# A change to a kernel

A Trainium2 kernel in Tile. Each change is traced through the code before it is run; then its result is given, and at the end why.

## The inputs

From the reference program:

~~~python
D_MODEL = 1024
BATCH = 1
SEQ = 1024
DEPTH = 2
CHUNK = 64
Q_BLOCK = 128
N_MIXERS = 2
EPS = 1e-6
A_HEADS = 8
A_LAT = 128
IDX_HEADS = 8
IDX_DIM = 64
TOPK_MAX = 256
A_Q_COLS = A_HEADS * A_LAT
A_IN_COLS = A_Q_COLS + A_LAT + IDX_HEADS * IDX_DIM + IDX_DIM + IDX_HEADS
B_HEADS = D_MODEL // 256
B_DK = D_MODEL // B_HEADS
B_DV = 2 * B_DK
B_IN_COLS = 2 * D_MODEL + 2 * (B_HEADS * B_DV)
ROPE_BASE = 10000.0
D_FF = 2816
CONV_W = 3
N_A = (DEPTH + N_MIXERS - 1) // N_MIXERS
N_B = DEPTH // N_MIXERS
kernel_name = 'hybrid_dsa_retention_convffn'
_drawn_inputs = setup_inputs
def setup_inputs(seed: int = 0) -> dict:
    key = jax.random.key(seed)
    ks = jax.random.split(key, 16)
    def nrm(k, shape, scale):
        return jax.random.normal(k, shape, jnp.float32) * scale
    return {
        'x': nrm(ks[0], (BATCH, SEQ, D_MODEL), 1.0),
        'norm_mix_g': 1.0 + nrm(ks[1], (DEPTH, D_MODEL), 0.02),
        'norm_ffn_g': 1.0 + nrm(ks[2], (DEPTH, D_MODEL), 0.02),
        'a_w_in': nrm(ks[3], (N_A, D_MODEL, A_IN_COLS), D_MODEL ** -0.5),
        'a_q_g': 1.0 + nrm(ks[4], (N_A, A_LAT), 0.02),
        'a_k_g': 1.0 + nrm(ks[5], (N_A, A_LAT), 0.02),
        'a_iq_g': 1.0 + nrm(ks[6], (N_A, IDX_DIM), 0.02),
        'a_ik_g': 1.0 + nrm(ks[7], (N_A, IDX_DIM), 0.02),
        'a_w_out': nrm(ks[8], (N_A, A_Q_COLS, D_MODEL), A_Q_COLS ** -0.5),
        'b_w_in': nrm(ks[9], (N_B, D_MODEL, B_IN_COLS), D_MODEL ** -0.5),
        'b_out_g': 1.0 + nrm(ks[10], (N_B, B_HEADS * B_DV), 0.02),
        'b_w_out': nrm(ks[11], (N_B, B_HEADS * B_DV, D_MODEL), (B_HEADS * B_DV) ** -0.5),
        'f_w_up': nrm(ks[12], (DEPTH, D_MODEL, 2 * D_FF), D_MODEL ** -0.5),
        'f_conv_w': nrm(ks[13], (DEPTH, CONV_W, 2 * D_FF), CONV_W ** -0.5),
        'f_conv_b': nrm(ks[14], (DEPTH, 2 * D_FF), 0.01),
        'f_w_down': nrm(ks[15], (DEPTH, D_FF, D_MODEL), D_FF ** -0.5),
    }
def setup_inputs(seed=0):
    import zlib
    import numpy as np
    out = dict(_drawn_inputs(seed))
    spreads = {}
    factors = {'a_q_g': 8.0,
     'a_k_g': 8.0,
     'a_iq_g': 3.569,
     'a_ik_g': 3.693,
     'b_out_g': 5.844,
     'f_conv_b': 4.841}
    for name, (base, spread) in spreads.items():
        noise = np.random.default_rng([zlib.crc32(name.encode()), seed]).standard_normal(out[name].shape)
        drawn = base * np.exp(spread * noise) if base else spread * noise
        out[name] = __import__('jax').numpy.asarray(drawn.astype(out[name].dtype))
    for name, factor in factors.items():
        out[name] = (out[name] * factor).astype(out[name].dtype)
    return out
~~~

## The kernel

This version passes the check below. Parts that the changes do not touch are left out, as marked.

~~~python
import numpy as np
from contextlib import ExitStack
from concourse import mybir
import concourse.bass as bass
F32 = mybir.dt.float32
F32R = mybir.dt.float32r
F16 = mybir.dt.float16
I32 = mybir.dt.int32
AF = mybir.ActivationFunctionType
ALU = mybir.AluOpType
PSUM = bass.MemoryType.PSUM
DRAM = bass.MemoryType.DRAM
D = 1024
T = 1024
H = 512
# ... lines 16 to 19 left out
TOPK = 256
INADM = -3.0e38
MASKED = -1.0e30
C_GMIX = 0
C_GFFN = 16
# ... lines 25 to 36 left out
AHEAD = 10
LAG = 3
IDX_FROM = 3
class Prog:
    def __init__(self, tc, ins, out):
        self.tc, self.nc, self.ins, self.out = tc, tc.nc, ins, out
    def plan_weights(self, phases):
        i = self.ins
        seq = []
        for ph, a in phases:
            if ph == "inproj":
                seq.append((i["wa_kw"], 576, False))
                seq += [(i["wa_in"][c], 1024, a == 1) for c in [8, 9, 10, 11, 12] + list(range(8))]
# ... lines 50 to 56 stand in the diff
                        seq += [(i["wb_qk"][n * 4 + c], 1024, False) for c in range(4)]
                        seq += [(i["wb_vg"][n, 0, kk], 1024, False) for kk in range(4)]
                    seq += [(i["wb_vg"][n, 1, kk], 1024, False) for kk in range(4)]
                    if n < 3:
                        seq += [(i["wb_qk"][(n + 1) * 4 + c], 1024, False) for c in range(4)]
                        seq += [(i["wb_vg"][n + 1, 0, kk], 1024, False) for kk in range(4)]
                    seq += [(i["wb_out"][n, mm], 1024, False) for mm in range(4)]
        self.wseq, self.wready, self.wpos = seq, [], 0
    def wprep(self):
        src, n, on_pool = self.wseq[len(self.wready)]
        nc = self.nc
        raw = self.wp.tile([128, 1024], F32, tag="raw", bufs=2, name="wraw")
        hi = self.wp.tile([128, 1024], F32R, tag="whi", bufs=3, name="whi")
        lo = self.wp.tile([128, 1024], F32R, tag="wlo", bufs=3, name="wlo")
        nc.sync.dma_start(raw[:, :n], src)
        nc.scalar.activation(hi[:, :n], raw[:, :n], AF.Copy)
        eng = nc.gpsimd if on_pool else nc.vector
        eng.tensor_tensor(lo[:, :n], raw[:, :n], hi[:, :n].bitcast(F32), ALU.subtract)
        self.wready.append((hi, lo))
    def prefetch(self, n):
        while len(self.wready) < n:
            self.wprep()
    def weight(self, ahead=2):
        i = self.wpos
        self.wpos += 1
        while len(self.wready) < min(i + 1 + ahead, len(self.wseq)):
            self.wprep()
        r = self.wready[i]
        self.wready[i] = None
        return r
    def bank(self):
        return self.pp.tile([128, 512], F32, tag="b", name="bank")
    def tmp(self, dt=F32):
        return self.tp.tile([128, 512], dt, tag="t2", name="t2")
    def small(self, n, dt=F32):
        return self.sp.tile([128, n], dt, tag=f"s{n}", bufs=6 if n <= 8 else 2, name=f"s{n}")
    def col(self, c):
        return self.cols[:, c:c + 1]
    def kc(self, c, n=1):
        return self.kon[:, c:c + n]
    def mm3(self, ps, ah, al, bh, bl, first, last):
        mm = self.nc.tensor.matmul
        mm(ps, ah, bh, start=first, stop=False)
        mm(ps, ah, bl, start=False, stop=False)
        mm(ps, al, bh, start=False, stop=last)
    def split_psum(self, hi, lo, ps, scale=None):
        nc = self.nc
        if scale is None:
            i = nc.scalar.activation(hi, ps, AF.Copy)
            j = nc.vector.tensor_tensor(lo, ps, hi.bitcast(F32), ALU.subtract)
        else:
            i = nc.scalar.activation(hi, ps, AF.Copy, scale=scale)
            j = nc.vector.scalar_tensor_tensor(lo, ps, scale, hi.bitcast(F32), op0=ALU.mult, op1=ALU.subtract)
# ... lines 110 to 112 left out
    def bcast(self, r, cols):
        ps = self.bank()
        for j, c in enumerate(cols):
# ... lines 116 to 118 left out
    def gain_split(self, x, gc, slots=None):
# ... lines 120 to 122 left out
        def chunk(k):
            return self.split_psum(hh[:, k], hl[:, k], x[:, k], self.col(gc + k))
        return hh, hl, chunk
    def all_chunks(self, x, gc, slots=None):
        hh, hl, chunk = self.gain_split(x, gc, slots)
        for k in range(8):
            chunk(k)
        return hh, hl
    def square_sum(self, x, k):
        nc = self.nc
        if k == 0:
            self.acc = self.tp.tile([128, 512], F32, tag="acc", bufs=1, name="acc")
            nc.scalar.activation(self.acc, x[:, k], AF.Square)
        else:
            sq = self.tmp()
# ... lines 138 to 149 left out
    def load_x(self, half, pool, tag, between=lambda k: None):
# ... lines 151 to 156 left out
    def later(self, lag, fn):
        self.pend.append((self.nproj + lag, fn))
    def flush(self, upto=None):
        while self.pend and (upto is None or self.pend[0][0] <= upto):
            self.pend.pop(0)[1]()
    def proj_T(self, hh, hl, t0=0, w=None):
        wh, wl = w or self.weight()
        ps = self.bank()
# ... lines 165 to 170 left out
    def in_proj(self, half, hh, hl, steps, also=lambda j, q, qs: None):
        nc = self.nc
        st = lambda i: self.tok[half][i]
        mm = nc.tensor.matmul
        s0 = half * H
        ea = lambda i: self.sel[:, 10 * i:10 * i + 10]
        def sums(ps, e, parts, first, last):
            for i, p in enumerate(parts):
                mm(ps, e, p, start=first and i == 0, stop=last and i == 1)
        def squares(ps):
            n, w = ps.shape
            sq, hi, lo = self.tmp()[:n, :w], self.tmp(F32R)[:n, :w], self.tmp(F32R)[:n, :w]
            nc.scalar.activation(sq, ps, AF.Square)
            nc.scalar.activation(hi, sq, AF.Copy)
            nc.gpsimd.tensor_tensor(lo, sq, hi.bitcast(F32), ALU.subtract)
            return hi, lo
        kct = self.k4.tile([128, 2, 512], F32, tag="k4", name="kct")
# ... lines 188 to 193 left out
        nc.scalar.activation(kt[:72], pk[:72], AF.Copy)
        sqk = squares(pk[:64])
        steps((0, 10)[half])
        pc = self.proj_T(hh, hl)
        nc.scalar.activation(ct, pc, AF.Copy)
# ... lines 199 to 201 left out
        if half == 0:
            self.later(1, lambda: self.mean_square(0))
        self.later(1, lambda: sums(pms[:10], ea(1), sqc, False, False))
        steps((0, 10)[half])
        q0 = 256 if half == 0 else 0
        qs = (self.ogp, self.hp)[half].tile([128, 8, H - q0], F32R, tag=("og", "h")[half], name="qs")
        for j in range(4):
            pq = self.proj_T(hh, hl, q0)
            sq = squares(pq[:, q0:])
            self.later(1, lambda j=j, sq=sq: sums(pms[:10, q0:], ea(2 + j), sq, False, j == 3))
            th, tl = self.tmp(F32R), self.tmp(F32R)
            self.split_psum(th[:, q0:], tl[:, q0:], pq[:, q0:], self.col(C_GQI))
# ... lines 214 to 220 stand in the diff
        def rms():
            pr, pw = self.bank(), self.bank()
            for j in range(4):
                nc.tensor.transpose(pr[:, j * 10:(j + 1) * 10], ms[:10, j * 128:(j + 1) * 128],
                                    self.ident[:10, :10])
                nc.tensor.transpose(pw[:, j * 8:(j + 1) * 8], kt[64:72, j * 128:(j + 1) * 128],
                                    self.ident[64:72, 64:72])
            v = self.small(40)
            vbc = v.rearrange("p (c b) -> p b c", b=4)
            nc.vector.tensor_tensor(vbc, self.kc(K_EPSA, 40).rearrange("p (b c) -> p b c", c=10),
                                    st(0).unsqueeze(2).to_broadcast([128, 4, 10]), ALU.mult)
# ... lines 232 to 234 left out
            nc.vector.scalar_tensor_tensor(
                self.wr[:, half * 4:half * 4 + 4], r[:, 8:].rearrange("p (c b) -> p b c", b=4), 8.0 ** -0.5,
                pw[:, :32].rearrange("p (b c) -> p b c", c=8), op0=ALU.mult, op1=ALU.mult)
            wr = self.wr[:, half * 4:half * 4 + 4]
            nc.vector.tensor_tensor(wr, wr, st(1).unsqueeze(2).to_broadcast([128, 4, 8]), ALU.mult)
        def idx_keys():
            bc = self.bcast(r, range(4))
            t = self.tmp()
            nc.vector.scalar_tensor_tensor(t[:64], kt[:64], self.cols[:64, C_GKI:C_GKI + 1], bc[:64],
                                           op0=ALU.mult, op1=ALU.mult)
            kh, kl = self.KH[:, s0:s0 + H], self.KL[:, s0:s0 + H]
            nc.scalar.activation(kh[:64], t[:64], AF.Copy)
# ... lines 247 to 249 left out
        def keys():
            bc = self.bcast(r, range(4, 8))
            t = self.tmp()
            nc.vector.scalar_tensor_tensor(t, ct, self.col(C_GK), bc, op0=ALU.mult, op1=ALU.mult)
            nc.scalar.activation(self.kTh[:, s0:s0 + H], t, AF.Copy)
            nc.vector.tensor_tensor(self.kTl[:, s0:s0 + H], t, self.kTh[:, s0:s0 + H].bitcast(F32), ALU.subtract)
            pv = self.bank()
            for j in range(4):
                nc.tensor.transpose(pv[:, j * 128:(j + 1) * 128], ct[:, j * 128:(j + 1) * 128], self.ident)
            for j in range(4):
                o = s0 + j * 128
                self.split_psum(self.cSh[:, o:o + 128], self.cSl[:, o:o + 128], pv[:, j * 128:(j + 1) * 128],
# ... lines 262 to 268 stand in the diff
        for j in range(8):
            pq = self.proj_T(hh, hl)
            steps((2, 6)[half])
            also(j, q, qs)
            sq = squares(pq)
            nc.scalar.activation(q[:, j], pq, AF.Copy, scale=self.col(C_GQ))
            def ssq(j=j, sq=sq):
                if j == 0:
                    pmq.append(self.bank())
                sums(pmq[0][:8], self.sel[:, 60 + 8 * j:68 + 8 * j], sq, j == 0, j == 7)
            self.later(1, ssq)
        def rms_q_copy():
            pmq.append(self.tmp())
            nc.scalar.activation(pmq[1][:8], pmq[0][:8], AF.Copy)
        def rms_q():
            ms = pmq[1]
            pr = self.bank()
            for j in range(4):
                nc.tensor.transpose(pr[:, j * 8:(j + 1) * 8], ms[:8, j * 128:(j + 1) * 128], self.ident[:8, :8])
            v = self.small(32)
            nc.vector.scalar_tensor_tensor(v.rearrange("p (b c) -> p b c", c=8),
                                           st(0).unsqueeze(2).to_broadcast([128, 4, 8]), 128 * EPS,
                                           pr[:, :32].rearrange("p (b c) -> p b c", c=8),
                                           op0=ALU.mult, op1=ALU.add)
            self.rsqrt(self.sq[:, half * 4:half * 4 + 4].rearrange("p b c -> p (b c)"), v, 32)
        self.later(1, rms_q_copy)
        self.later(2, rms_q)
        return q, qs
    @staticmethod
    def segs(L):
        if L <= 512:
            return [(0, L)]
        a = 512 if L - 512 >= 256 else 384
        return [(0, a), (a, L - a)]
    def indexer(self, b, qs, t0, masks):
        nc = self.nc
        L = 128 * (b + 1)
        o = 128 * ((b * (b + 1) - 6) // 2)
        masks[b] = sc = self.sc[:, o:o + L]
        for h in range(8):
            for (o, n) in self.segs(L):
                ps = self.bank()
                nc.tensor.matmul(ps[:, :n], qs[:, h, t0:t0 + 128], self.KH[:, o:o + n], start=True, stop=False)
                nc.tensor.matmul(ps[:, :n], qs[:, h, t0:t0 + 128], self.KL[:, o:o + n], start=False, stop=True)
                rl = self.tmp()
                nc.scalar.activation(rl[:, :n], ps[:, :n], AF.Relu)
                w = self.wr[:, b, h:h + 1]
                if h == 0:
                    nc.vector.tensor_scalar(sc[:, o:o + n], rl[:, :n], w, None, op0=ALU.mult)
                else:
                    nc.vector.scalar_tensor_tensor(sc[:, o:o + n], rl[:, :n], w, sc[:, o:o + n],
                                                   op0=ALU.mult, op1=ALU.add)
# ... lines 321 to 376 stand in the diff
        if g == 0:
            t0 = (b % 4) * 128
            qh = self.k4.tile([128, 8, 128], F32R, tag="k4", name="qh")
            ql = self.k4.tile([128, 8, 128], F32R, tag="k4", name="ql")
            qb = q[:, :, t0:t0 + 128]
            nc.scalar.activation(qh, qb, AF.Copy)
            nc.gpsimd.tensor_tensor(ql, qb, qh.bitcast(F32), ALU.subtract)
            self.qhl = (qh, ql)
        qh, ql = self.qhl
# ... lines 386 to 422 stand in the diff
        po = self.bank()
        def values(j, th, tl):
            self.mm3(po, self.cSh[:, j * 128:(j + 1) * 128], self.cSl[:, j * 128:(j + 1) * 128], th, tl,
                     j == 0, j == nk - 1)
        last = []
        for j in range(nk):
            pt = self.bank()
            for i in range(4):
                nc.tensor.transpose(pt[:, i * 128:(i + 1) * 128], lg[:, i, j * 128:(j + 1) * 128], self.ident)
            th, tl = self.tmp(F32R), self.tmp(F32R)
            self.split_psum(th, tl, pt)
            if len(last) == LAG:
                values(*last.pop(0))
            last.append((j, th, tl))
            yield
        for w in last:
            values(*w)
        pov = po.rearrange("p (h t) -> p h t", t=128)
        self.split_psum(oth[:, 4 * g:4 * g + 4, t0:t0 + 128], otl[:, 4 * g:4 * g + 4, t0:t0 + 128], pov)
        yield
    def out_proj(self, half, oth, otl, also=lambda m: None):
        nc = self.nc
        x = self.load_x(half, self.xp, "x")
        for m in range(8):
            ps = self.proj_T(oth, otl)
            nc.vector.tensor_tensor(x[:, m], x[:, m], ps, ALU.add)
            self.square_sum(x, m)
            nc.sync.dma_start(self.xd[0][half][m], x[:, m])
            also(m)
        return x
    def rotary(self, hh, hl, oh, ol, keep=None):
# ... lines 454 to 457 left out
        for d, (a, b, op) in enumerate(((p0, p1, ALU.subtract), (p1, p0, ALU.add))):
            u, v = keep[:, d] if keep is not None else self.tmp(), self.tmp()
            nc.vector.tensor_tensor(u, a, cos, ALU.mult)
            nc.vector.tensor_tensor(v, b, sin, ALU.mult)
            nc.vector.tensor_tensor(u, u, v, op)
            nc.scalar.activation(oh[:, d], u, AF.Copy)
            nc.vector.tensor_tensor(ol[:, d], u, oh[:, d].bitcast(F32), ALU.subtract)
    def tok_proj(self, hh, hl):
        ps = [self.bank() for _ in range(4)]
        for kk in range(4):
            wh, wl = self.weight()
            for j in range(4):
                for k2 in range(2):
                    k = kk * 2 + k2
                    w_h, w_l = wh[:, k2 * 512:(k2 + 1) * 512], wl[:, k2 * 512:(k2 + 1) * 512]
                    a, b = hh[:, k, j * 128:(j + 1) * 128], hl[:, k, j * 128:(j + 1) * 128]
                    self.mm3(ps[j], a, b, w_h, w_l, k == 0, k == 7)
        return ps
    def retention(self, half, x, h=None, then=None, also=lambda n: None):
        nc = self.nc
        hh, hl = h or self.all_chunks(x, C_GMIX + 8)
        kz = self.stat.tile([128, 4, 4], F32, tag="kz", name="kz")
        kn = self.stat.tile([128, 4, 4], F32, tag="kn", name="kn")
        ke = self.stat.tile([128, 4, 4], F32, tag="ke", name="ke")
        tok = lambda i: self.tok[half][i]
        def scales():
            r2 = self.small(4)
            nc.vector.tensor_tensor(r2, tok(1), tok(1), ALU.mult)
            for dst, c, w in ((kn, K_A, r2), (kz, K_Z, r2), (ke, K_EG, tok(0))):
                nc.vector.tensor_tensor(dst, self.kc(c, 16).rearrange("p (n j) -> p n j", j=4),
                                        w.unsqueeze(1).to_broadcast([128, 4, 4]), ALU.mult)
        self.later(2, scales)
        self.cs = self.l1.tile([128, 2, 512], F32, tag="cs", name="cs")
        nc.sync.dma_start(self.cs, self.ins["cossin"][half])
        def qk_proj(n):
            qh = self.l1.tile([128, 2, 512], F32R, tag="qh", name="qh1")
            ql = self.l1.tile([128, 2, 512], F32R, tag="ql", name="ql1")
            self.rotary(hh, hl, qh, ql)
            kh = self.l1.tile([128, 2, 512], F32R, tag="kh", name="kh1")
            kl = self.l1.tile([128, 2, 512], F32R, tag="kl", name="kl1")
            kf = self.l1.tile([128, 2, 512], F32, tag="kf", name="kf") if half == 0 else None
            self.rotary(hh, hl, kh, kl, kf)
            return qh, ql, kh, kl, kf
        def v_proj():
            v = self.ogp.tile([128, 2, 4, 512], F32R, tag="og", name="v")
            for j, ps in enumerate(self.tok_proj(hh, hl)):
                self.split_psum(v[:, 0, j], v[:, 1, j], ps)
            return v[:, 0], v[:, 1]
        nxt = qk_proj(0)
        nxtv = v_proj()
        for n in range(4):
            qh, ql, kh, kl, kf = nxt
            vh, vl = nxtv
            sT = []
            for i in range(4):
# ... lines 513 to 519 left out
                sh = self.l1.tile([128, 512 - 128 * i], F32R, tag=f"th{i}", name=f"sTh{i}")
                sl = self.l1.tile([128, 512 - 128 * i], F32R, tag=f"tl{i}", name=f"sTl{i}")
                a = kn[:, n, i:i + 1]
                t = self.tmp()
                nc.vector.scalar_tensor_tensor(t[:, :128], ps[:, o:o + 128], a, self.kc(K_CAUS, 128),
                                               op0=ALU.mult, op1=ALU.mult)
                nc.scalar.activation(sh[:, :128], t[:, :128], AF.Copy)
# ... lines 527 to 544 left out
            for j in range(4):
# ... lines 546 to 555 left out
                sq = self.tmp()
                ss = self.small(1)
                nc.scalar.activation(sq, ps, AF.Square, accum_out=ss)
                ms = self.small(1)
# ... lines 560 to 579 left out
            if n < 3:
                nxt = qk_proj(n + 1)
# ... lines 582 to 607 left out
    def normaliser(self, x, gc, half):
        rbc = self.tp.tile([128, 512], F32, tag="rbc", bufs=1, name="rbc")
        self.nc.scalar.activation(rbc, self.bcast(self.tok[half][1], range(4)), AF.Copy)
        def chunk(k):
# ... lines 612 to 623 left out
    def add(self, o, a, b, op=ALU.add):
        self.nc.vector.tensor_tensor(o, a, b, op)
    def up_raw(self, l, c):
        raw = self.wp.tile([128, 1024], F32, tag="raw", bufs=2, name="wraw")
        self.nc.sync.dma_start(raw, self.ins["wf_up"][l, c])
        return raw
    def halves(self, raw, hi=None, lo=None):
        hi = self.wp.tile([128, 1024], F32R, tag="whi", bufs=3, name="whi") if hi is None else hi
# ... lines 632 to 634 left out
    def prep_b(self, l, c, raw, s3, own=None):
        add = self.add
        rb = self.up_raw(l, NFF + c)
        a11, a12, a21, a22 = raw[:, :512], raw[:, 512:], rb[:, :512], rb[:, 512:]
        t3 = s3.tile([128, 512], F32, tag="t3", name="t3")
        add(t3, a11, a21, ALU.subtract)
        add(a21, a21, a22)
        s1, a22 = self.halves(rb, *(own or ()))
        add(a11, rb[:, :512], a11, ALU.subtract)
        add(a12, a12, a11, ALU.subtract)
        s2, s4 = self.halves(raw)
        hi, lo = (s3.tile([128, 512], F32R, tag=t, name=t) for t in ("whi3", "wlo3"))
        return s1, s2, self.halves(t3, hi, lo)[0], s4, a22
    def first_inputs(self, x0):
        B = [self.hp.tile([128, 2, 4, 512], F32R, tag="h", name=n) for n in ("B11", "B21")]
        def chunks():
            for t, o in zip(B, (0, 4)):
                for k in (0, 2):
                    self.split(self.two(t, 0, k), self.two(t, 1, k), self.two(x0, o + k))
                    yield
        return B, chunks()
    def first_products(self, cs, B):
        nc = self.nc
        def out(ps, c, i):
            t = self.tmp()
            nc.scalar.activation(t, ps, AF.Copy)
            nc.sync.dma_start(self.pd[i][c], t)
        last = None
        for c in list(cs) + [None]:
            cur = None
            if c is not None:
                hi, lo = self.weight()
                a = self.bank()
                self.product(a, (hi[:, :512], lo[:, :512]), B[0], True, False)
                out(a, c, 0)
                cur = c, a, (hi[:, 512:], lo[:, 512:])
                yield
            if last:
                self.product(last[1], last[2], B[1], False, True)
# ... lines 674 to 680 stand in the diff
            chunk(k)
# ... lines 682 to 687 stand in the diff
            add(t2, x1[:, 4 + k], x0[:, k], ALU.subtract)
            self.split(T2[:, 0, k], T2[:, 1, k], t2)
            add(x0[:, 4 + k], x0[:, 4 + k], t2, ALU.subtract)
        for k in (0, 2):
            self.split(two(T4, 0, k), two(T4, 1, k), two(x0, 4 + k))
        for k in (0, 2):
            self.split(two(B22, 0, k), two(B22, 1, k), two(x1, 4 + k))
        for k in (0, 2):
            add(two(x1, k), two(x1, 4 + k), two(x1, k), ALU.subtract)
            self.split(two(T3, 0, k), two(T3, 1, k), two(x1, k))
        return T1, T2, T4, B22, T3
    def conv(self, l, c, ct, u):
        nc = self.nc
        w = lambda j: self.col(C_CONV + (l * 44 + c) * 4 + j)
        nc.scalar.activation(u, ct, AF.Identity, bias=w(3), scale=w(2))
        nc.vector.scalar_tensor_tensor(u[:, 1:], ct[:, :1023], w(1), u[:, 1:], op0=ALU.mult, op1=ALU.add)
        nc.vector.scalar_tensor_tensor(u[:, 2:], ct[:, :1022], w(0), u[:, 2:], op0=ALU.mult, op1=ALU.add)
    def ffn_first(self, x, tt, s3):
        nc, add = self.nc, self.add
# ... lines 707 to 714 stand in the diff
            c, a, a22, p1, (ca, cb, ua, ub) = p
            self.product(a, a22, T4, False, True)
            add(cb[:, :512], a, p1)
            self.conv(0, c, ca, ua)
            nc.scalar.activation(ua, ua, AF.Silu)
            nc.sync.dma_start(self.ud[0][0][c], ua)
            if late(c):
# ... lines 722 to 725 left out
        for c in range(NFF):
            s1, s2, s3_, s4, a22 = nxt
# ... lines 728 to 733 left out
            self.product(d, s1, T1, True, False)
# ... lines 735 to 739 left out
            self.product(a, s2, T2, True, False)
            u2 = self.tmp()
            add(u2, a, p1)
            self.product(d, s4, B22, False, True)
            add(ca[:, 512:], d, u2)
            if c + 1 < NFF:
                own = self.hp.tile([128, 2, 1024], F32R, tag="h", name="wb")
                nxt = self.prep_b(0, c + 1, self.up_raw(0, c + 1), s3, (own[:, 0], own[:, 1]))
            self.product(a, s3_, T3, False, False)
# ... lines 749 to 751 left out
        return self.down(0, tt, late)
    def ffn_whole(self, l, x):
        nc, add = self.nc, self.add
        x0, x1 = x
        two = self.two
        pre_n = PRE[l]
        def prep_a(c):
            raw = self.up_raw(l, c)
            return raw, self.halves(raw)
        def first(wa, keep=None):
            a, e = self.bank(), self.bank()
            self.product(a, wa[0], B11, True, False)
            p1 = self.tmp()
            nc.scalar.activation(p1, a, AF.Copy)
            self.product(e, wa[1], B21, True, True)
# ... lines 767 to 770 left out
        chunk = self.normaliser(x0, C_GFFN + 8 * l, 0)
        for k in range(8):
            chunk(k)
        yield
        (B11, B21), ch = self.first_inputs(x0)
        for _ in ch:
            pass
        wa = [prep_a(0)]
        yield
        pre = [first(wa[0][1])]
        tt, s3 = yield
        wa += [prep_a(c) for c in range(1, pre_n)]
        pre.append(first(wa[1][1]))
        self.mean_square(1)
# ... lines 785 to 792 stand in the diff
            ca, cb, ua, ub = (cu[c % 2][:, i] for i in range(4))
            if pre:
                a, c11 = pre.pop(0)
                nc.scalar.activation(ca[:, :512], c11, AF.Copy)
            else:
                a, _ = first(wn, ca[:, :512])
            d = self.bank()
            self.product(d, s1, T1, True, False)
            p5 = self.tmp()
            nc.scalar.activation(p5, d, AF.Copy)
            self.product(a, s2, T2, False, False)
            u2 = self.tmp()
            nc.scalar.activation(u2, a, AF.Copy)
            f = self.bank()
            self.product(f, a22, T4, True, True)
            p4 = self.tmp()
            nc.scalar.activation(p4, f, AF.Copy)
            self.product(d, s4, B22, False, True)
            add(ca[:, 512:], d, u2)
            self.product(a, s3_, T3, False, True)
            add(cb[:, :512], a, p4)
            add(cb[:, 512:], a, p5)
            if c + 1 < NFF:
                raw, wn = prep_a(c + 1) if c + 1 >= pre_n else (self.up_raw(l, c + 1), None)
                nxt = self.prep_b(l, c + 1, raw, s3)
# ... lines 818 to 822 left out
        self.down(l, tt, lambda c: False)
    def down(self, l, tt, late):
        nc, add = self.nc, self.add
# ... lines 826 to 828 left out
        def dn(i):
            g0, n, m = todo[i]
            raw = self.wp.tile([128, 1024], F32, tag="raw", bufs=2, name="wraw")
            nc.sync.dma_start(raw[:, :n * 128], self.ins["wf_dn"][l, m][:, g0 * 128:(g0 + n) * 128])
            hi = self.wp.tile([128, 1024], F32R, tag="whi", bufs=3, name="whi")
# ... lines 834 to 872 left out
        hs = None
        ahead = []
        for i, (g0, n, m) in enumerate(todo):
# ... lines 876 to 879 left out
            if m == 0 and not final:
                ahead = list(range(g0 + n, g0 + n + groups[i // 8 + 1][1]))
            if m >= 2 and ahead:
                gate(ahead.pop(0))
            if l == 0 and final:
                if m == 0:
                    hs = self.gain_split(y[0], C_GMIX + 8)
# ... lines 887 to 902 left out
    def run(self):
        nc, tc = self.nc, self.tc
        self.pend, self.nproj, self.tok = [], 0, [None, None]
        self.plan_weights([("inproj", 0), ("inproj", 1), ("outproj", 0), ("up", (0, NFF - PRE[0])), ("outproj", 1),
                           ("up", (NFF - PRE[0], NFF))])
        with ExitStack() as es:
# ... lines 909 to 927 left out
            self.sq = cp.tile([128, 8, 8], F32, name="sq")
# ... lines 929 to 935 left out
            with tc.tile_pool(name="og0", bufs=2, reuse_waits="tile") as self.ogp, \
                    tc.tile_pool(name="l0", bufs=1, reuse_waits="tile") as l0, \
                    tc.tile_pool(name="k4", bufs=4, reuse_waits="tile") as self.k4:
                self.KH = self.k4.tile([128, 1024], F32R, tag="k4", name="KH")
                self.KL = self.k4.tile([128, 1024], F32R, tag="k4", name="KL")
                for n in ("kTh", "kTl", "cSh", "cSl"):
                    setattr(self, n, l0.tile([128, 1024], F32R, name=n))
                m3 = l0.tile([128, 384], F32, name="m3")
                masks = {0: m3[:, 128:384], 1: m3[:, 0:256]}
                gens = []
                def steps(n):
                    for _ in range(n):
                        while gens:
                            try:
                                next(gens[0])
                                gens.append(gens.pop(0))
                                break
                            except StopIteration:
                                gens.pop(0)
                def get_ot():
                    if not ot:
                        ot.append(self.ogp.tile([128, 8, 512], F32R, tag="og", name="oth"))
                        ot.append(self.ogp.tile([128, 8, 512], F32R, tag="og", name="otl"))
                    return ot
                ot = []
                self.prefetch(1)
                nc.sync.dma_start(self.cols, self.ins["cols"])
                x0 = self.load_x(0, self.ogp, "og", lambda k: self.prefetch(2) if k == 4 else None)
# ... lines 964 to 967 left out
                h0 = self.gain_split(x0, C_GMIX, ((self.xp, "x"), (self.hp, "h")))
                for k in range(8):
                    ins = h0[2](k)
                with tc.issue_after(ins[0].ins), tc.issue_after(ins[1].ins):
                    for k in range(8):
                        self.square_sum(x0, k)
                self.prefetch(PF)
                x1 = self.load_x(1, l0, "sc")
                nc.sync.dma_start(m3, self.ins["m3"])
                h1 = self.gain_split(x1, C_GMIX, ((self.ogp, "og"), (self.hp, "h")))
                def ahead():
                    for k in range(8):
                        h1[2](k)
                        yield
                    for k in range(8):
# ... lines 983 to 1011 stand in the diff
                for k in range(8):
                    chunk(k)
                B, ch = self.first_inputs(x[0])
# ... lines 1015 to 1021 stand in the diff
                B, ch = self.first_inputs(x[0])
                x[1] = self.out_proj(1, *ot, lambda m: next(ch, None))
                for i, _ in enumerate(self.first_products(range(NFF - PRE[0], NFF), B)):
                    if i == 2:
                        self.mean_square(1)
            pools = lambda: (tc.tile_pool(name="T", bufs=5, reuse_waits="tile"),
                             tc.tile_pool(name="s3", bufs=1, reuse_waits="tile"))
            tt, s3 = pools()
            self.plan_weights([("ret", 0), ("ret", 1)])
            with tt as tt, s3 as s3:
                x, h = self.ffn_first(x, tt, s3)
            with tc.tile_pool(name="og1", bufs=2, reuse_waits="tile") as self.ogp, \
                    tc.tile_pool(name="l1", bufs=1, reuse_waits="tile") as self.l1:
# ... lines 1035 to 1040 left out
                self.later(1, lambda: self.mean_square(0))
                self.retention(0, x[0], h, None, second)
                self.later(1, lambda: self.mean_square(0))
                last = self.ffn_whole(1, x)
                self.retention(1, x[1], None, last)
            tt, s3 = pools()
            with tt as tt, s3 as s3:
                for _ in iter(lambda: last.send((tt, s3)), None):
                    pass
def constants():
# ... lines 1051 to 1066 left out
    for n in range(4):
        lg = np.log1p(-2.0 ** (-5.0 - n))
# ... lines 1069 to 1081 left out
def layout(x, norm_mix_g, norm_ffn_g, a_w_in, a_q_g, a_k_g, a_iq_g, a_ik_g, a_w_out,
# ... lines 1083 to 1085 left out
    def stat(w):
        k, m = w.shape
        return c(w.reshape(k // 128, 128, m // 128, 128).transpose(2, 1, 0, 3).reshape(m // 128, 128, k))
    wa = a_w_in[0]
# ... lines 1090 to 1127 left out
~~~

## The check

Each version is built for the chip and then run in the instruction-level simulator with its race detector on. The run must end, and the outputs must be finite and agree with the reference within bounds. A version can fail by a data race, a semaphore race, a deadlock, NaN or inf, wrong values, a read of memory that it has not written, or a refusal by the build. The simulator fills memory that was never written with NaN and refuses most reads of bytes that still belong to an earlier tile. Tile gives a tile its slot at its first write; tiles of one tag take their slots in the order in which the code first writes them, while other ready work may be reordered; a deadlock over slots is found when the kernel is built.

## Change 1, to the kernel above

~~~diff
--- before.py
+++ after.py
@@ -50,7 +50,7 @@
             elif ph == "outproj":
                 seq += [(i["wa_out"][m], 1024, a == 0) for m in range(8)]
             elif ph == "up":
-                seq += [(i["wf_up"][0, c], 1024, True) for c in range(*a)]
+                seq += [(i["wf_up"][0, c], 1024, False) for c in range(*a)]
             elif ph == "ret":
                 for n in range(4):
                     if n == 0:
@@ -214,7 +214,7 @@
             for (dst, src) in ((qs[0:64, 2 * j], th[0:64, q0:]), (qs[64:128, 2 * j], tl[0:64, q0:]),
                                (qs[0:64, 2 * j + 1], tl[64:128, q0:]), (qs[64:128, 2 * j + 1], th[64:128, q0:])):
                 nc.sync.dma_start(dst.bitcast(F32), src.bitcast(F32))
-            steps((2, 10)[half])
+            steps((3, 10)[half])
         ms, r = self.tmp(), self.small(40)
         def rms_copy():
             nc.scalar.activation(ms[:10], pms[:10], AF.Copy)
@@ -262,7 +262,7 @@
                                 st(1)[:, j:j + 1])
         self.later(1, rms_copy)
         self.later(2, rms)
-        self.later((4, 3)[half], idx_keys)
+        self.later(3, idx_keys)
         self.later(5, keys)
         q = self.xp.tile([128, 8, 512], F32, tag="x", name="q")
         pmq = []
@@ -321,56 +321,69 @@
             if h == 7:
                 nc.vector.memset(sc[0:64, L - 64:], INADM)
             yield
-    def topk(self, scs, scratch):
-        V = self.nc.vector
+    def topk(self, tag, scs, near, far):
+        nc = self.nc
+        V = nc.vector
         B = len(scs)
         Ls = [sc.shape[1] for sc in scs]
-        sml = lambda n, dt=F32: self.stat.tile([128, B], dt, tag=f"k{n}{B}", name=f"tk{n}")
+        sml = lambda n, dt=F32: self.stat.tile([128, B], dt, tag=f"k{n}{tag}", name=f"tk{n}")
         cnt, need = sml("c"), sml("n")
-        best, bit, thr = sml("s", I32), sml("b", I32), sml("t", I32)
+        bit, thr = sml("b", I32), sml("t", I32)
         t = thr.bitcast(F32)
         def count(of, op):
-            for b in range(B):
-                V.tensor_scalar(scratch[:, 0, :Ls[b]], scs[b], of(b), None, op0=op, op1=ALU.add,
-                                accum_out=cnt[:, b:b + 1])
-                yield
-        yield from count(lambda b: 0.0, ALU.is_ge)
-        V.tensor_scalar(best, cnt, TOPK - 0.5, -1.0, op0=ALU.is_lt, op1=ALU.mult)
-        V.tensor_scalar(thr, best, 1 << 30, None, op0=ALU.bitwise_xor)
+            nc.gpsimd.tensor_scalar(far[:, :Ls[1]], scs[1], of(1), 1.0, op0=op, op1=ALU.mult)
+            nc.scalar.activation(far[:, :Ls[1]], far[:, :Ls[1]], AF.Copy, accum_out=cnt[:, 1:2])
+            V.tensor_scalar(near[:, :Ls[0]], scs[0], of(0), None, op0=op, op1=ALU.add, accum_out=cnt[:, 0:1])
+        count(lambda b: 0.0, ALU.is_ge)
+        yield
+        V.tensor_scalar(bit, cnt, TOPK - 0.5, -1.0, op0=ALU.is_lt, op1=ALU.mult)
+        V.tensor_scalar(thr, bit, 1 << 30, None, op0=ALU.bitwise_xor)
         for k in range(30, -1, -1):
-            yield from count(lambda b: t[:, b:b + 1], ALU.is_ge)
-            V.tensor_scalar(bit, cnt, TOPK - 0.5, float(1 << k), op0=ALU.is_ge, op1=ALU.mult)
-            V.scalar_tensor_tensor(thr, bit, (1 << k) >> 1, best, op0=ALU.bitwise_xor, op1=ALU.bitwise_xor)
-            V.tensor_tensor(best, best, bit, ALU.bitwise_xor)
-        yield from count(lambda b: t[:, b:b + 1], ALU.is_gt)
+            count(lambda b: t[:, b:b + 1], ALU.is_ge)
+            yield
+            V.tensor_scalar(bit, cnt, TOPK - 0.5, float(1 << k), op0=ALU.is_lt, op1=ALU.mult)
+            V.scalar_tensor_tensor(thr, bit, (1 << k) >> 1, thr, op0=ALU.bitwise_xor, op1=ALU.bitwise_xor)
+        count(lambda b: t[:, b:b + 1], ALU.is_gt)
+        yield
         V.tensor_scalar(need, cnt, -1.0, float(TOPK), op0=ALU.mult, op1=ALU.add)
-        for b in range(B):
-            nth, eq = scratch[:, 0, :Ls[b]], scratch[:, 1, :Ls[b]]
-            V.tensor_scalar(eq, scs[b], t[:, b:b + 1], None, op0=ALU.is_equal)
+        for b in (0, 1):
+            nth, eq = near[:, :Ls[b]], far[:, :Ls[b]]
+            nc.gpsimd.tensor_scalar(eq, scs[b], t[:, b:b + 1], 1.0, op0=ALU.is_equal, op1=ALU.mult)
             V.tensor_tensor_scan(nth, eq, eq, 0.0, ALU.add, ALU.max)
             yield
             V.scalar_tensor_tensor(eq, nth, need[:, b:b + 1], eq, op0=ALU.is_le, op1=ALU.mult)
             yield
             V.scalar_tensor_tensor(scs[b], scs[b], t[:, b:b + 1], eq, op0=ALU.is_gt, op1=ALU.add)
-            V.tensor_scalar(scs[b], scs[b], -1.0, -MASKED, op0=ALU.add, op1=ALU.mult)
+            nc.scalar.activation(scs[b], scs[b], AF.Copy, bias=MASKED, scale=-MASKED)
             yield
     def attention(self, blocks, q, masks, get_ot):
         items = [(b, g) for b in blocks for g in range(2)]
-        nxt = self.att_probs(*items[0], q, masks)
-        for _ in nxt:
+        lgs = []
+        def probs():
+            for b, g in items:
+                yield from self.att_probs(b, g, q, masks)
+                lgs.append(self.lg)
+        ahead = probs()
+        for _ in range(5):
+            next(ahead)
             yield
+        made = 5
         for n, (b, g) in enumerate(items):
-            lg = self.lg
-            ahead = self.att_probs(*items[n + 1], q, masks) if n + 1 < len(items) else iter(())
+            while len(lgs) <= n:
+                if next(ahead, 0) == 0:
+                    break
+                made += 1
             nk = b + 1
-            done = 0
-            for j, _ in enumerate(self.att_values(b, g, lg, *get_ot())):
-                while done < 5 and done * (nk + 1) < AHEAD * (j + 1):
+            upto = 5 * min(n + 1 + (2 if b < 3 else 1), len(items))
+            done, m0 = 0, made
+            for j, _ in enumerate(self.att_values(b, g, lgs[n], *get_ot())):
+                while made < upto and (made - m0) * (nk + 1) < AHEAD * (j + 1):
                     next(ahead, None)
-                    done += 1
+                    made += 1
                 yield
-            for _ in ahead:
-                pass
+            while made < 5 * min(n + 2, len(items)):
+                next(ahead, None)
+                made += 1
     def att_probs(self, b, g, q, masks):
         nc = self.nc
         L, nk, mask = max(256, 128 * (b + 1)), b + 1, masks[b]
@@ -386,37 +399,44 @@
         if b >= 4:
             lg = self.hp.tile([128, 4, L], F32, tag="h", name="lg")
         else:
-            if b == 0 and g == 0:
+            if b != 1 and g == 0:
                 self.lg2 = self.hp.tile([128, 2, 4, 512], F32, tag="h", name="lg2")
             o = 256 if b == 1 else 0
             lg = self.lg2[:, g, :, o:o + L]
         self.lg = lg
-        last = None
-        def normalise(i, sm):
-            rs = self.small(1)
-            nc.vector.reciprocal(rs, sm)
-            nc.gpsimd.tensor_scalar(lg[:, i, :nk * 128], lg[:, i, :nk * 128], rs, 1.0, op0=ALU.mult, op1=ALU.mult)
-        for i in range(4):
+        def scores(i, ms):
             h = 4 * g + i
-            mx = []
-            for (o, n) in self.segs(L):
+            last = INADM
+            for (o, n), m in zip(self.segs(L), ms):
                 ps = self.bank()
                 self.mm3(ps[:, :n], qh[:, h], ql[:, h], self.kTh[:, o:o + n], self.kTl[:, o:o + n], True, True)
-                m = self.small(1)
-                nc.vector.tensor_tensor_reduce(lg[:, i, o:o + n], ps[:, :n], mask[:, o:o + n], 1.0,
-                                               mx[-1] if mx else INADM, ALU.add, ALU.max, m)
-                mx.append(m)
-            s = self.sq[:, b, h:h + 1]
-            nm = self.small(1)
-            nc.vector.scalar_tensor_tensor(nm, mx[-1], -1.0, s, op0=ALU.mult, op1=ALU.mult)
-            sm = self.small(1)
-            nc.scalar.activation(lg[:, i], lg[:, i], AF.Exp, bias=nm, scale=s, accum_out=sm)
-            if last:
-                normalise(*last)
-            last = (i, sm)
-            yield
-        normalise(*last)
-        yield
+                nc.vector.tensor_tensor_reduce(lg[:, i, o:o + n], ps[:, :n], mask[:, o:o + n], 1.0, last,
+                                               ALU.add, ALU.max, m)
+                last = m
+        def probs(hs, mx):
+            n = len(hs)
+            s = self.sq[:, b, 4 * g + hs[0]:4 * g + hs[0] + n]
+            nm, sm, rs = self.small(n), self.small(n), self.small(n)
+            nc.vector.scalar_tensor_tensor(nm, mx, -1.0, s, op0=ALU.mult, op1=ALU.mult)
+            for j, i in enumerate(hs):
+                nc.scalar.activation(lg[:, i], lg[:, i], AF.Exp, bias=nm[:, j:j + 1], scale=s[:, j:j + 1],
+                                     accum_out=sm[:, j:j + 1])
+            return lambda: (nc.vector.reciprocal(rs, sm), [nc.gpsimd.tensor_scalar(
+                lg[:, i, :nk * 128], lg[:, i, :nk * 128], rs[:, j:j + 1], 1.0, op0=ALU.mult, op1=ALU.mult)
+                for j, i in enumerate(hs)])
+        group = 2 if b >= 4 else 1
+        last = lambda: None
+        for i in range(4):
+            if i % group == 0:
+                mx = [self.small(group) for _ in self.segs(L)]
+            scores(i, [m[:, i % group:i % group + 1] for m in mx])
+            if i % group == group - 1:
+                now = probs(list(range(i + 1 - group, i + 1)), mx[-1])
+                last()
+                last = now
+            yield 1
+        last()
+        yield 1
     def att_values(self, b, g, lg, oth, otl):
         nc = self.nc
         nk, t0 = b + 1, (b % 4) * 128
@@ -674,7 +694,7 @@
                 out(last[1], last[0], 1)
                 yield
             last = cur
-    def second_inputs(self, x0, x1, tt, chunk):
+    def second_inputs(self, x0, x1, tt, chunk, after):
         two, add = self.two, self.add
         T1, T2, T4, B22, T3 = [tt.tile([128, 2, 4, 512], F32R, tag="T", name=n) for n in ("T1", "T2", "T4", "B22", "T3")]
         for k in (0, 2):
@@ -682,6 +702,7 @@
             chunk(k + 1)
             add(two(x0, k), two(x1, k), two(x0, k), ALU.subtract)
             self.split(two(T1, 0, k), two(T1, 1, k), two(x0, k))
+        after()
         for k in range(4):
             chunk(4 + k)
             t2 = self.tmp()
@@ -707,8 +728,10 @@
         x0, x1 = x
         chunk = self.normaliser(x1, C_GFFN, 1)
         late = lambda c: c >= DOWN[0][0][0][1]
-        nxt = self.prep_b(0, 0, self.up_raw(0, 0), s3)
-        T1, T2, T4, B22, T3 = self.second_inputs(x0, x1, tt, chunk)
+        nxt = []
+        T1, T2, T4, B22, T3 = self.second_inputs(x0, x1, tt, chunk, lambda: nxt.append(
+            self.prep_b(0, 0, self.up_raw(0, 0), s3)))
+        nxt = nxt[0]
         cu = [self.xp.tile([128, 4, 1024], F32, tag="x", name="cu") for _ in range(2)]
         held = None
         def finish(p):
@@ -785,8 +808,10 @@
         pre.append(first(wa[2][1]))
         chunk = self.normaliser(x1, C_GFFN + 8 * l, 1)
         pre += [first(w) for _, w in wa[3:]]
-        nxt = self.prep_b(l, 0, wa[0][0], s3)
-        T1, T2, T4, B22, T3 = self.second_inputs(x0, x1, tt, chunk)
+        nxt = []
+        T1, T2, T4, B22, T3 = self.second_inputs(x0, x1, tt, chunk, lambda: nxt.append(
+            self.prep_b(l, 0, wa[0][0], s3)))
+        nxt = nxt[0]
         cu = [self.xp.tile([128, 4, 1024], F32, tag="x", name="cu") for _ in range(2)]
         for c in range(NFF):
             s1, s2, s3_, s4, a22 = nxt
@@ -983,29 +1008,31 @@
                         self.square_sum(x1, k)
                         yield
                 gens.append(ahead())
-                q0, qs0 = self.in_proj(0, *h0[:2], steps)
-                steps(100)
-                self.sc = l0.tile([128, 4224], F32, tag="sc", name="sc")
-                for b in (2, 3):
-                    for _ in self.indexer(b, qs0, (b - 2) * 128, masks):
-                        pass
-                    self.flush(self.nproj + b - 1)
+                near = l0.tile([128, 1024], F16, name="near")
+                far = [l0.tile([128, n], F16, name="far") for n in (768, 1024)]
+                def index(blocks):
+                    idx = []
+                    def also(j, q, qs):
+                        if j == IDX_FROM:
+                            if blocks[0] == 2:
+                                steps(100)
+                                self.sc = l0.tile([128, 4224], F32, tag="sc", name="sc")
+                            idx.append((None for b in blocks
+                                        for _ in self.indexer(b, qs, (b - blocks[0]) * 128, masks)))
+                        if j >= IDX_FROM:
+                            for _ in range(-(-8 * len(blocks) // (8 - IDX_FROM))):
+                                next(idx[0], None)
+                    return also
+                q0, qs0 = self.in_proj(0, *h0[:2], steps, index((2, 3)))
                 self.mean_square(1)
-                scratch = l0.tile([128, 2, 1024], F16, name="scratch")
-                gens.append(self.topk([masks[2], masks[3]], scratch))
-                idx = []
-                def index(j, q, qs):
-                    if j == IDX_FROM:
-                        idx.append((None for b in (4, 5, 6, 7) for _ in self.indexer(b, qs, (b - 4) * 128, masks)))
-                    if j >= IDX_FROM:
-                        for _ in range(-(-32 // (8 - IDX_FROM))):
-                            next(idx[0], None)
-                q1, qs1 = self.in_proj(1, *h1[:2], steps, index)
+                gens.append(self.topk("a", [masks[3], masks[2]], near, far[0]))
+                q1, qs1 = self.in_proj(1, *h1[:2], steps, index((4, 5, 6, 7)))
                 steps(200)
-                gens.append(self.topk([masks[b] for b in (4, 5, 6, 7)], scratch))
+                gens.append(self.topk("b", [masks[4], masks[5]], near, far[0]))
+                gens.append(self.topk("c", [masks[7], masks[6]], near, far[1]))
                 for _ in self.attention(range(4), q0, masks, get_ot):
-                    steps(1)
-                x[0] = self.out_proj(0, *ot, lambda m: steps(5))
+                    pass
+                x[0] = self.out_proj(0, *ot, lambda m: steps(2))
                 ot.clear()
                 self.mean_square(0)
                 chunk = self.normaliser(x[0], C_GFFN, 0)
@@ -1015,7 +1042,7 @@
                 for _ in ch:
                     pass
                 for _ in self.first_products(range(NFF - PRE[0]), B):
-                    steps(3)
+                    steps(2)
                 steps(200)
                 for _ in self.attention(range(4, 8), q1, masks, get_ot):
                     pass
~~~

### Trace

1. Hunks in order.
- `plan_weights`: the "up" weights' `lo` subtract moves from gpsimd to vector (tags `raw`, `whi`, `wlo`).
- `steps((3, 10)[half])`: `ahead` is driven faster in half 0.
- `idx_keys` lag becomes 3 in both halves (KH, KL).
- `topk`: takes a tag and `near`/`far`, drops `best`, uses gpsimd, ACT and vector for the counts, has new stat tags, and handles two blocks per call.
- `attention`: one `probs` generator over all items, list `lgs`.
- `att_probs`: `lg2` made at b=0, 2, 3; statistics in groups of two for b>=4 (tag `s2`).
- `second_inputs`: `after()` calls `prep_b` midway; the two FFN callers follow.
- `run`: `near`, two `far` tiles in `l0`, `index(blocks)` for both halves, generators a, b, c, fewer steps.

2. Weights. `lo = raw - hi` on vector has the operand forms that other entries already use with `False`. No shape changes.

3. Half 0 timing. `acc` has one buffer: is it rewritten too early? `ahead` does eight chunks, then `square_sum`. With 3 steps per j the ninth step falls in j=2, while `mean_square(0)` was queued with lag 1 before the loop and comes due at the next projection. At j==3 `steps(100)` exhausts `ahead` (16 yields) before `self.sc` takes tag `sc` from x1, so the printed readers of x1 come first.

4. Indexer in half 0. It reads KH, KL and `wr` at j=3. The queue has `rms_copy` at N+1, `rms` at N+2, `idx_keys` at N+3; the projections j=0, 1, 2 reach N+3. Both producers precede the read. Blocks 2 and 3 need 16 yields; ceil(16/5)=4 for five j gives 20. Blocks 4..7 need 32; 7*5=35. All masks are scored before their `topk`. The removed `flush` leaves `rms_q_copy` and `rms_q` to run in in_proj(1), before attention reads `self.sq`.

5. Threshold arithmetic. Old `thr = best ^ (1<<k)`. The new code flips bit k back when count < 256, then flips k-1, which gives the same candidate. At k=0 the second flip is 0 and `thr` equals the old `best`. The final mask `x*1e30 - 1e30` gives 0 for 1 and -1e30 for 0.

6. Widths. Pair a is 512/384 with far 768; pair b is 640/768 with far 768; pair c is 1024/896 with far 1024. `near` is 1024. In bounds. Gpsimd touches SBUF only. Counts up to 1024 are exact in F16.

7. Is `near` safe between b and c? `steps` does `next(gens[0])` and then `gens.append(gens.pop(0))`, so b and c strictly alternate. In step 34 b scans into `near` and yields; c's step 34 scans into `near`; b's step 35 reads `nth`. Blocks 4 and 5 therefore read the cumulative counts of blocks 7 and 6. The order is fixed by the trace, so this is not a race. Without ties each row has one equal element and `need` is 1; the foreign count is 0 or 1, so `nth <= need` still holds. Only ties, chiefly exact zeros from eight dead relus, change a choice. A logic fault, but with a small expected effect.

8. Which slots do the two `far` tiles get? `far = [l0.tile([128, n], F16, name="far") for n in (768, 1024)]` gives no tag, in `l0` with `bufs=1`. The default tag is the tile's name, and tiles of one tag share the pool's slots. The loop `for n in ("kTh", "kTl", "cSh", "cSl")` uses one call site and needs four live tiles with bufs=1, which fits a tag taken from `name`. Here both names are "far", so both tiles have one slot, sized for 1024.

9. Follow the slot. far[0] is first written by a and is used again by b until b's last `eq` operations. far[1] is first written in c's first step: `nc.gpsimd.tensor_scalar(far[:, :Ls[1]], scs[1], ...)`. It must wait until far[0] is released, which comes only after b's last access.

10. Can the scheduler run b to its end first? c's first count writes `cnt[:, 1:2]` from far[1]; `bit` and `thr` read `cnt`; c's second count writes `near` with scalar `t[:, 0:1]`, so it depends on far[1]. b's third count writes `near` after that in trace order, a WAW edge. b's later counts, and so its final `eq` work on far[0], depend on c's second count. Thus far[0] release -> b's end -> c's second `near` write -> far[1] written -> far[0] release. This is a cycle that no reordering of ready work opens.

11. Attention. Five `next` calls trace item 0; the sixth appends its `lg` before item 1 replaces `self.lg`. At n=7 the last `next` appends and returns 0. For b<4 the `lg2` tiles A (items 0-3), B (4, 5) and C (6, 7) serve; C is first written at n=4, after item 3's values. Two slots suffice. For b>=4 items n and n+1 are live.

12. Small tiles. Tag `s2` has six buffers: two mx, nm and sm, then two mx. The next nm needs the first mx, already read by its second segment; `rs` needs nm, read by its exps. No cycle there. `qh`/`ql` of two blocks fit the four k4 slots once KH and KL are dead.

13. `second_inputs`. `after()` appends the `prep_b` result before `nxt = nxt[0]`; `raw` of `wa[0]` is held a little longer. The first `s1` use stays later. PRE and some pool sizes are in left-out lines.

14. Ranking. The shared slot of the two `far` tiles is met at build time, on every schedule, provided the tag follows `name`, as step 8 indicates. The clobbered `near` would come only afterwards, and would probably stay within bounds. The forecast is a deadlock over slots.

Verdict before the run: it deadlocks (chance of passing: 29 in 100).

### Result

The version deadlocked.

~~~text
DeadlockException: Deadlock detected!
Tile far_357 (needed by I-3130, InstTensorScalarPtr from kernel.py::334) is waiting for a slot of tag 'far' (without tag= or offset=, a tile's tag is its name) of pool 'l0' (bufs=1); all of that tag's slots are held by far_356.
Tile x_5570 (needed by I-5571, InstDMACopy from kernel.py::155) is waiting for a slot of tag 'x' (without tag= or offset=, a tile's tag is its name) of pool 'x' (bufs=2); all of that tag's slots are held by q_1613, x_3075.
Tile qh_4861 (needed by I-4863, InstActivation from kernel.py::395) is waiting for a slot of tag 'k4' of pool 'k4' (bufs=4); all of that tag's slots are held by qh_4398, qh_4593, ql_4399, ql_4594.
Tile wraw_5688 (needed by I-5691, InstDMACopy from kernel.py::71) is waiting for a slot of tag 'raw' of pool 'w' (bufs=2); all of that tag's slots are held by wraw_5612, wraw_5650.
Tile whi_5613 (needed by I-5616, InstActivation from kernel.py::72) is waiting for a slot of tag 'whi' (without tag= or offset=, a tile's tag is its name) of pool 'w' (bufs=3); all of that tag's slots are held by whi_4304, whi_4347, whi_5576.
Tile bank_4468 (needed by I-4469, InstMatmult from kernel.py::99) is waiting for a slot of tag 'b' of pool 'ps' (bufs=8); all of that tag's slots are held by bank_4405, bank_4410, bank_4415, bank_4420, bank_4433, bank_4438, bank_4443, bank_4448.
If the tiles on a line above must be live at the same time, raise bufs= for their tag or give some of them another tag.
  line 1151, in kernel: with _tile.TileContext(nc, schedule_with_timeline_sim=True) as tc:
~~~

## Trying a fix

Steps 8 to 10 found it: far_356 holds the only slot of tag far in l0 (bufs=1), and far_357 waits at I-3130. The other waiting lines follow downstream. Separate names cure it; step 7's overwrite of near needs scan and comparison in one step.

~~~diff
--- before.py
+++ after.py
@@ -351,5 +351,4 @@
             nc.gpsimd.tensor_scalar(eq, scs[b], t[:, b:b + 1], 1.0, op0=ALU.is_equal, op1=ALU.mult)
             V.tensor_tensor_scan(nth, eq, eq, 0.0, ALU.add, ALU.max)
-            yield
             V.scalar_tensor_tensor(eq, nth, need[:, b:b + 1], eq, op0=ALU.is_le, op1=ALU.mult)
             yield
@@ -1010,5 +1009,5 @@
                 gens.append(ahead())
                 near = l0.tile([128, 1024], F16, name="near")
-                far = [l0.tile([128, n], F16, name="far") for n in (768, 1024)]
+                far = [l0.tile([128, n], F16, name=f"far{n}") for n in (768, 1024)]
                 def index(blocks):
                     idx = []
~~~

The names far768 and far1024 give each tile its own slot, so c's first write no longer waits for b's end. Without the yield, `nth` is read before the other generator writes `near`, and `eq` stays in its own tile. Both generators are still drained before attention on blocks 4 to 7. The new cost is 1536 bytes per partition in l0, whose room rests on left-out pool lines; a second fault hidden in the attention slots is the other risk. Chance of passing: 77 in 100.

The patched version was refused by the build.

~~~text
ValueError: Not enough space for pool "k4" with 16 kb per partition, max_allocated=0 in MemoryType.SB. There was 15.71875 kb per partition left
  Pool allocated at kernel.py:962
  line 1151, in kernel: Prog(tc, ins, out).run()
  line 932, in run: with ExitStack() as es:
~~~

### A second try, on top of the first

The run shows that the first cause was right but its patch fell short: two slots no longer fit. Pool k4 needs 16 kb and 15.71875 kb is left, 288 bytes too few. The first try turned one 2048-byte slot of `far` into 1536 plus 2048 bytes in l0. With one slot of 2048 bytes, next to `near`, the build had reached the scheduler. A repair has to return at least 288 bytes without two tiles in one slot. One `far` of 1024 columns passed to all three `topk` calls does it: a single tile has no second tile to wait for. Each count writes and reads `far` before its yield. Only `eq` lives in it over the yield after the `is_le` line, where b and c would overwrite one another, so that yield goes too.

~~~diff
--- before.py
+++ after.py
@@ -352,5 +352,4 @@
             V.tensor_tensor_scan(nth, eq, eq, 0.0, ALU.add, ALU.max)
             V.scalar_tensor_tensor(eq, nth, need[:, b:b + 1], eq, op0=ALU.is_le, op1=ALU.mult)
-            yield
             V.scalar_tensor_tensor(scs[b], scs[b], t[:, b:b + 1], eq, op0=ALU.is_gt, op1=ALU.add)
             nc.scalar.activation(scs[b], scs[b], AF.Copy, bias=MASKED, scale=-MASKED)
@@ -1009,5 +1008,5 @@
                 gens.append(ahead())
                 near = l0.tile([128, 1024], F16, name="near")
-                far = [l0.tile([128, n], F16, name=f"far{n}") for n in (768, 1024)]
+                far = l0.tile([128, 1024], F16, name="far")
                 def index(blocks):
                     idx = []
@@ -1025,9 +1024,9 @@
                 q0, qs0 = self.in_proj(0, *h0[:2], steps, index((2, 3)))
                 self.mean_square(1)
-                gens.append(self.topk("a", [masks[3], masks[2]], near, far[0]))
+                gens.append(self.topk("a", [masks[3], masks[2]], near, far))
                 q1, qs1 = self.in_proj(1, *h1[:2], steps, index((4, 5, 6, 7)))
                 steps(200)
-                gens.append(self.topk("b", [masks[4], masks[5]], near, far[0]))
-                gens.append(self.topk("c", [masks[7], masks[6]], near, far[1]))
+                gens.append(self.topk("b", [masks[4], masks[5]], near, far))
+                gens.append(self.topk("c", [masks[7], masks[6]], near, far))
                 for _ in self.attention(range(4), q0, masks, get_ot):
                     pass
~~~

The l0 total returns to that of the version that reached the scheduler, so k4 should get its 16 kb. Tile orders accesses to `near` and `far` in program order, and neither holds a live value at a yield, so b and c may alternate without a cycle or a wrong mask. All widths are at most 1024. What remains is a fault further on that the deadlock hid, in the attention or FFN slots or in numbers. Chance of passing: 80 in 100.

The patched version passed the check.

The run confirms that one `far` of 1024 columns removes the wait and fits; the patched version was not run on a chip. The refusal of the first try was over room and not over a wait, so it did not show that the first cause was right, as the second try says; it showed only that separate names alone do not give a version that builds. The run of the second patch bears the cause out. The patch cures the fault. It gives up the separate `far` of pair c, so the counts and the final work of b and c take turns on one tile, and two yields in the final loop. No run tested the removal of those yields alone, so its effect on the values is not proven.

## Why change 1 failed

The rule that decides the case is the one the message prints: without `tag=` or `offset=`, a tile's tag is its name, so the two tiles that the comprehension makes in `l0`, both named "far", share the slots of one tag. A call whose name changes with the loop, as for `kTh` and `kTl`, gives separate tags. Before the change a single `scratch` tile served every ranking, and one `topk` generator was finished before the next was added, so no second tile could wait.

The link from the waiting tile back to b goes through `near` and is read from the code; the message does not print it. The first try showed a second limit: two slots cost more room than one. A single tile needs no second slot, but interleaved generators may then share it only if no value lives in it over a yield at which another generator can overwrite it.

On a chip. The build stops while the instructions are being ordered, so no program exists and nothing reaches a chip.

The trace in hindsight. Steps 8 to 10 decided it, and they hold. Step 3 has one false detail: `steps(100)` at j==3 does not exhaust `ahead`. The printed calls make 12 steps in the loop of four and then two per q projection, so all 16 yields are used at j=1 and the generator ends at j=2. Its conclusion, that the printed readers of x1 come before `self.sc`, stands. Steps 4, 11 and 13 lean partly on left-out lines: where `flush` is called, pool sizes and PRE.

The second fault, in step 7, recounts correctly: b and c each scan into `near` on their 34th step, and b reads `nth` on its 35th. In the patched version the scan and the read of `nth` stand in one step. Whether the overwritten counts would have exceeded the bounds, as step 14 weighs, was not run. The trace did not weigh what two separate slots would cost in space; the first try met that limit.

To carry over. When a change creates several tiles in a comprehension or loop without `tag=`, compare their names with the pool's `bufs`, and count the room that separate slots would take. If the users are interleaved generators, also look for a shared buffer that makes the first user wait for the second, or that holds a live value over a yield at which the other user writes it.
